# A change to a kernel

A Trainium2 kernel in raw Bass. Each change is traced through the code before it is run; then its result is given, and at the end why.

## The inputs

From the reference program:

~~~python
D_MODEL = 1024
BATCH = 1
SEQ = 256
DEPTH = 2
CHUNK = 64
D_HEAD = 64
QBLOCK = 128
ROPE_THETA = 10000.0
EPS = 1e-6
A_HEADS = 4
A_DV = 2 * D_HEAD
B_HEADS = 8
B_LOOKBACK = 8
B_BAND = (B_LOOKBACK + 1) * CHUNK
B_MAX_REL = 256
B_REL_SIZE = CHUNK + B_MAX_REL
C_HEADS = 4
C_DV = 2 * D_HEAD
N_BRANCH = 3
D_FF = 2816
A_QK = A_HEADS * 2 * D_HEAD
A_V = A_HEADS * A_DV
B_QKV = B_HEADS * D_HEAD
C_QK = C_HEADS * D_HEAD
C_V = C_HEADS * C_DV
SPLITS = (A_QK, A_QK, A_V, B_QKV, B_QKV, B_QKV, C_QK, C_QK, C_V, C_V, N_BRANCH * D_MODEL)
IN_COLS = sum(SPLITS)
DEPTH_2 = 1
GRID_W = 64
CTX_LEN = 256
D_MIX = D_MODEL
F_WIDTH = D_MIX // 4
N_FGROUPS = 4
FGROUP_DIM = F_WIDTH // N_FGROUPS
SSD_WIDTH = D_MIX - F_WIDTH
SSD_HEAD_DIM = 64
SSD_HEADS = SSD_WIDTH // SSD_HEAD_DIM
SSD_GROUPS = 4
HEADS_PER_GROUP = SSD_HEADS // SSD_GROUPS
D_STATE = 128
BC_WIDTH = SSD_GROUPS * D_STATE
CONV_DIM = SSD_WIDTH + 2 * BC_WIDTH
D_CONV = 7
CHUNK_2 = 128
XBC_OFF = F_WIDTH + SSD_WIDTH
def setup_inputs(seed=0):
    out = dict(first_inputs(seed))
    for name, value in second_inputs(seed + 1).items():
        if name != "x":
            out[name + "_2"] = value
    return out
def setup_inputs(seed=0):
    import zlib
    import numpy as np
    out = dict(_drawn_inputs(seed))
    spreads = {}
    factors = {'ffn1_norm': 3.332,
     'a_q_norm': 4.504,
     'a_k_norm': 4.52,
     'a_lambda_q1': 4.159,
     'a_subln': 4.328,
     'b_q_norm': 8.0,
     'b_k_norm': 8.0,
     'c_out_norm': 16.975,
     'ffn2_norm': 4.953,
     'b_ada_2': 13.679,
     'g_post_mix_2': 23.712,
     'g_post_ffn_2': 23.832,
     'conv_b_2': 46.529,
     'd_skip_2': 46.222,
     'g_ssd_2': 23.336,
     'a_lambda_q2': 3.685,
     'b_rel_bias': 3.731,
     'ctx_2': 8.0,
     'c_ctx_2': 7.156,
     'g_pre_mix_2': 7.481,
     'g_pre_ffn_2': 6.224,
     'a_log_2': 3.793}
    for name, (base, spread) in spreads.items():
        noise = np.random.default_rng([zlib.crc32(name.encode()), seed]).standard_normal(out[name].shape)
        drawn = base * np.exp(spread * noise) if base else spread * noise
        out[name] = __import__('jax').numpy.asarray(drawn.astype(out[name].dtype))
    for name, factor in factors.items():
        out[name] = (out[name] * factor).astype(out[name].dtype)
    return out
~~~

## The kernel

This version passes the check below. Parts that the changes do not touch are left out, as marked.

~~~python
import math
from contextlib import ExitStack
import numpy as np
import concourse.bass as bass
from concourse import mybir
F32 = mybir.dt.float32
F32R = mybir.dt.float32r
ALU = mybir.AluOpType
ACT = mybir.ActivationFunctionType
AX = mybir.AxisListType
P = 128
D = 1024
KT = D // P
S = 256
ST = S // P
DEPTH = 2
DFF = 2816
FC = DFF // P
FI = FC // 2
HD = 64
EPS = 1e-6
BLK = 16
SLAB = BLK * P
FFN_SLABS = 3 * FI
# ... lines 25 to 27 left out
NGATE = 12
BR0 = GATE0 + NGATE
WOUT0 = BR0 + 6
# ... lines 31 to 37 stand in the diff
TURN2 = WOUT20 + 3
BLOCK2_SLABS = FFN30 + FFN_SLABS
# ... lines 40 to 47 left out
LAYER_USES = [(TURN + FFN_SLABS) // 3 + (1 if s == 1 else 0) for s in range(3)]
class Section:
    def __init__(self, before, first, turn):
        self.before, self.first, self.turn = before, first, turn
    def at(self, pos, i=0):
        slot, uses = place(pos, self.turn)
        return slot, self.before[slot] + i + uses, self.first + 3 * i + pos
# ... lines 55 to 57 left out
BLOCK2 = Section([DEPTH * u for u in LAYER_USES], DEPTH * LAYER_SLABS, TURN2)
class Steps:
    def __init__(self, eng, sem):
        self.eng, self.sem, self.base, self.n = eng, sem, 0, 0
    def done(self, ins):
        self.n += 1
        ins.then_inc(self.sem, 1)
        self.eng.wait_ge(self.sem, self.base + self.n)
# ... lines 66 to 80 left out
ADA_GROUPS = 12
TAPS = 7
ROW = 64
NH = 12
NG = 4
# ... lines 86 to 98 stand in the diff
    def at(name, shape, dtype, offset):
        return nc.alloc_sbuf_tensor_at(name, shape, dtype, offset=offset)
    def sb(name, shape, dtype=F32):
# ... lines 102 to 104 left out
    raw = sb("raw", [P, 3, SLAB])
    whi = sb("whi", [P, 3, SLAB], F32R)
    wlo = sb("wlo", [P, 3, SLAB], F32R)
# ... lines 108 to 111 left out
    ident = sb("ident", [P, P])
    ones = sb("ones", [P, P])
# ... lines 114 to 118 left out
    t_gate = at("t_gate", [P, 512], F32, f0)
    t_up = at("t_up", [P, 512], F32, f0 + 2048)
    t_exp = at("t_exp", [P, 512], F32, f0 + 4096)
    t_hid = at("t_hid", [P, 512], F32, f0 + 6144)
# ... lines 123 to 128 left out
    gate_sig = sb("gate_sig", [P, 3 * KT, S])
# ... lines 130 to 144 left out
    tmp = sb("tmp", [P, 2, 1024])
# ... lines 146 to 168 left out
    def over(name, shape, dtype=F32):
# ... lines 170 to 195 left out
    c_t = over("c_t", [P, NG, S])
# ... lines 197 to 203 stand in the diff
    dtT = at("dtT", [P, 512], F32, d0 + 8192)
# ... lines 205 to 210 stand in the diff
    assert spare[0] <= 229344, spare[0]
# ... lines 212 to 218 left out
    mods = part2(96).rearrange("p (m v) -> p m v", v=2)
    amix = part2(16).rearrange("p (m v) -> p m v", v=2)
    affn, gmix, gffn = part2(8), part2(8), part2(8)
    silu_c = part2(16).rearrange("p (m v) -> p m v", v=2)
    cexp = part2(16).rearrange("p (m v) -> p m v", v=2)
# ... lines 224 to 227 left out
    ps = ctx.enter_context(nc.psum_tensor("ps", [P, 8, 512], F32))
    ps_flat = ps[:, :, :].rearrange("p b n -> p (b n)")
    def sem(name):
        return ctx.enter_context(nc.semaphore(name))
    landed = [sem(f"slab_landed{s}") for s in range(3)]
    hi_done = [sem(f"slab_hi_done{s}") for s in range(3)]
    lo_done = [sem(f"slab_lo_done{s}") for s in range(3)]
    used = [sem(f"slab_used{s}") for s in range(3)]
# ... lines 236 to 238 left out
    bias_landed = sem("bias_landed")
# ... lines 240 to 277 stand in the diff
    tok_done, tok_ready = sem("tok_done"), sem("tok_ready")
# ... lines 279 to 283 left out
    NATT = 17
    TA, SA1, SA0, TB, WA, PVA, SB1, SB0, TC, WB1, PVB1, WB0, PVB0, SC, PVC, TYAB, TYC = range(NATT)
    def wait_chunk(eng, c):
        if c % 2 == 0 and c < 22:
            eng.wait_ge(proj2_done, c // 2 + 1)
        else:
            wait_slab(eng, BLOCK2, WIN20 + c // 2)
    def vec2(name):
        a, b = PC[name]
        return pc[:, a:b]
# ... lines 294 to 300 stand in the diff
        for dst, src in ((ident, "ident"), (ones, "ones"), (gains_all, "gains"), (rope_cos, "rope_cos"),
                         (rope_sin, "rope_sin"), (decay, "decay")):
# ... lines 303 to 314 stand in the diff
                for s in range(3):
                    load(sec, s, i)
            load(sec, TURN, 0)
            with sp.Fori(0, FI) as i:
                for s in range(3):
                    load(sec, TURN + 1 + s, i)
# ... lines 321 to 335 stand in the diff
        with sp.Fori(0, FI) as i:
            for s in range(3):
                load(BLOCK2, TURN2 + 1 + s, i)
        sp.wait_ge(x_final, 4)
        sp.dma_start(t["out"], xT[:, :, :]).then_inc(out_stored, 16)
        sp.wait_ge(out_stored, 16)
    @block.gpsimd
    def _(pool):
        def cut_lo(sec, pos, i):
            slot, uses, _ = sec.at(pos, i)
# ... lines 346 to 351 stand in the diff
                for s in range(3):
                    cut_lo(sec, s, i)
            cut_lo(sec, TURN, 0)
# ... lines 355 to 361 stand in the diff
        with pool.Fori(0, FI) as i:
# ... lines 363 to 365 left out
    def _(act):
        step = Steps(act, act_step)
# ... lines 368 to 380 stand in the diff
            act.activation(rsq0[:, 0:width], rsq0[:, 0:width], ACT.Exp, scale=-0.5).then_inc(rsq_ready, 1)
# ... lines 382 to 396 stand in the diff
        with act.Fori(0, DEPTH) as l:
# ... lines 398 to 417 left out
            def group(g):
# ... lines 419 to 421 left out
                for tt in range(ST):
                    ins = act.activation(group_out[g](tt), ps[:, 2 * (g % 2) + tt, :], ACT.Identity,
                                         scale=rscale[:, S + tt:S + tt + 1])
                ins.then_inc(proj_evac, 1)
            def small_rsqrt(k, width):
                act.wait_ge(stats_ready, 4 * l + k + 1)
                step.done(act.activation(small[:, 32:32 + width], small[:, 0:width], ACT.Ln))
                act.activation(small[:, 32:32 + width], small[:, 32:32 + width], ACT.Exp,
                               scale=-0.5).then_inc(stats_rsq, 1)
            def evacuate(stage, dst, banks):
                act.wait_ge(att_full, l * NATT + stage + 1)
                act.activation(dst, ps_flat[:, 2048:2048 + banks], ACT.Copy).then_inc(att_free, 1)
            def exps(k, score, keys, col):
                act.wait_ge(max_ready, 4 * l + k + 1)
                for m in range(8):
                    ins = act.activation(score[:, m, :], score[:, m, :], ACT.Exp,
                                         bias=small[:, 128 + 8 * k + m:129 + 8 * k + m],
                                         accum_out=small[:, 160 + 8 * k + m:161 + 8 * k + m])
# ... lines 440 to 447 stand in the diff
            act.activation(small[:, 226:228], small[:, 224:226], ACT.Exp).then_inc(lam_exp, 1)
# ... lines 449 to 481 left out
            evacuate(WB0, pT[:, 0:8, :], 1024)
# ... lines 483 to 489 stand in the diff
            gate_exp(7)
            evacuate(PVC, y_c[:, :, :], 1024)
# ... lines 492 to 499 left out
            act.wait_ge(att_full, l * NATT + TYAB + 1)
            act.activation(yT_hi[:, 0:8, :], ps_flat[:, 2048:4096], ACT.Copy).then_inc(yT_hi_ready, 1)
            act.wait_ge(att_full, l * NATT + TYC + 1)
            act.activation(yT_hi[:, 8:12, :], ps_flat[:, 2048:3072], ACT.Copy).then_inc(yT_hi_ready, 1)
            for q in range(6):
                cut_hi(sec, BR0 + q + 3)
            for half in range(2):
                act.wait_ge(m_ready, 2 * l + half + 1)
# ... lines 508 to 516 left out
            assert step.n == ACT_LAYER_STEPS, step.n
# ... lines 518 to 524 stand in the diff
            step.done(act.activation(rsqa[:, 0:width], var2[:, 0:width], ACT.Ln))
            act.activation(rsqa[:, 0:width], rsqa[:, 0:width], ACT.Exp, scale=-0.5).then_inc(rsq2_ready, 1)
# ... lines 527 to 542 stand in the diff
            for c in (2 * p, 2 * p + 1):
# ... lines 544 to 547 left out
            if p == 2:
                act.wait_ge(dt_abs, 1)
                act.activation(du, dabs, ACT.Exp, scale=-1.0).then_inc(dt_exp, 1)
            if p == 3:
                act.wait_ge(dt_u, 1)
                act.activation(dln, dabs, ACT.Ln).then_inc(dt_ln, 1)
        act.wait_ge(sums_done, 1)
        act.activation(tail_exp, ps[:, 6, 128:224], ACT.Exp).then_inc(tail_exp_ready, 1)
# ... lines 556 to 562 stand in the diff
            act.activation(dst, ps[:, 4 + j % 2, :].rearrange("p (t n) -> p t n", n=P), ACT.Copy).then_inc(tok_ready, 1)
# ... lines 564 to 566 left out
        for k in range(8):
# ... lines 568 to 570 left out
            for bank, dst, signal in ((6, ce, ce_exp), (4, seg, seg_exp)):
                act.activation(dst[:, k % 2, :, :, :].rearrange("p d h n -> p d (h n)"), ps[:, bank:bank + 2, 0:384],
                               ACT.Exp).then_inc(signal, 1)
# ... lines 574 to 581 left out
        for j in range(4):
            wait_slab(act, BLOCK2, WOUT20 + j)
# ... lines 584 to 593 left out
        for j in range(4):
            if j < 3:
                act.wait_ge(acc_done, 3 * 2 * DEPTH + j + 1)
            else:
                wait_slab(act, BLOCK2, FFN30 + FFN_SLABS - 1)
            act.activation(sq[:, 2 * j:2 * j + 2, :], ps[:, j, :], ACT.Square).then_inc(sq2_ready, 1)
        rsqrt2(4, S)
    @block.tensor
# ... lines 602 to 608 stand in the diff
# ... lines 609 to 622 left out
        def ffn(sec, pos0, f, n):
            def chunk_pair(pos, bank, i, first):
                slot = weights(sec, pos, i)
                for c in range(2):
                    for k in range(KT):
                        if first and c == 0 and k % 2 == 0:
                            pe.wait_ge(h_lo_ready, 4 * n + k // 2 + 1)
                        ins = block3(ps[:, bank, c * S:(c + 1) * S], slot, c * KT + k, hhi[:, k, :],
# ... lines 631 to 649 stand in the diff
# ... lines 650 to 652 left out
            with pe.Fori(2, FI) as i:
# ... lines 654 to 660 stand in the diff
                                 hid_hi[:, k, :], hid_lo[:, k, :], start=False, stop=(k == 1), skip=True)
# ... lines 662 to 667 stand in the diff
            n = 3 * l
            ffn(sec, 0, 2 * l, n)
            def group(g):
                if g >= 2:
                    pe.wait_ge(proj_evac, NGRP * l + g - 1)
                for half in range(2):
# ... lines 674 to 685 left out
                    ins.then_inc(used[slot], 1)
# ... lines 687 to 693 stand in the diff
                ins.then_inc(att_full, 1)
            def scores(k, width):
# ... lines 696 to 703 left out
            def gate_slab(k):
# ... lines 705 to 707 left out
                else:
                    pe.wait_ge(gsig_scaled, NGATE * l + k - 3)
# ... lines 710 to 714 left out
                ins.then_inc(used[slot], 1)
# ... lines 716 to 784 left out
            for j in range(2):
                for par in range(2):
                    rows = slice(64 * par, 64 * par + 64)
                    for kt in range(2):
                        width = S - kt * P
# ... lines 790 to 803 left out
# ... lines 804 to 819 stand in the diff
                    for k in range(4):
                        kk = 4 * (q // 2) + k
                        ins = block3(ps_flat[:, c:c + S], slot, mm * 4 + k, yT_hi[:, kk, :], yT_lo[:, kk, :],
                                     start=(k == 0), stop=(k == 3))
                ins.then_inc(used[slot], 1)
            for q in range(4):
# ... lines 826 to 832 left out
                ins.then_inc(used[slot], 1)
# ... lines 834 to 863 stand in the diff
                    pe.wait_ge(sq2_ready, waits[j // (count // len(waits))])
                ins = pe.matmul(ps[:, bank, 0:src.shape[2]], ones[:, :], src[:, j, :],
# ... lines 866 to 868 left out
        def projection(c):
            width = 512 if c <= 10 else S
            slot = weights(BLOCK2, WIN20 + c // 2)
            if 4 <= c:
                before = c - 4
                if before == 0:
                    pe.wait_ge(dtT_ready, 1)
                elif before <= NCONV:
                    pe.wait_ge(conv_ready, before)
                else:
                    pe.wait_ge(uz_evac, before - NCONV)
# ... lines 880 to 886 left out
            else:
                ins.then_inc(used[slot], 1)
# ... lines 889 to 1000 left out
    def _(dve):
        step = Steps(dve, dve_step)
        done = step.done
        def tt_(out, a, b, op):
            return dve.tensor_tensor(out, a, b, op)
# ... lines 1006 to 1017 left out
        def split(n, g, update):
            def low(j):
                dve.wait_ge(h_hi_ready, 4 * n + j + 1)
                tt_(hlo[:, 2 * j:2 * j + 2, :], gx[:, j % 2, :], hhi[:, 2 * j:2 * j + 2, :].bitcast(F32),
                    ALU.subtract).then_inc(h_lo_ready, 1)
# ... lines 1023 to 1045 left out
        def ffn(sec, pos0, f, scaled):
            def hidden(i):
                r2 = rscale[:, 0:S].unsqueeze(1).to_broadcast([P, 2, S])
                g2, u2 = (x[:, :].rearrange("p (a b) -> p a b", a=2) for x in (t_gate, t_up))
# ... lines 1050 to 1061 stand in the diff
                    ALU.subtract).then_inc(hid_lo_ready, 1)
            wait_slab(dve, sec, pos0 + 1)
            hidden(0)
            base, n0 = step.base, step.n
            with dve.Fori(1, FI) as i:
                step.base, step.n = base + n0 + (i - 1) * DVE_FFN_STEPS, 0
                wait_slab(dve, sec, pos0 + 3, i - 1)
# ... lines 1069 to 1074 stand in the diff
            sec = layer_section(l)
            step.base, step.n = l * DVE_LAYER_STEPS, 0
# ... lines 1077 to 1091 left out
            dve.tensor_reduce(lam_v, prod, AX.X, ALU.add).then_inc(lam_ready, 1)
# ... lines 1093 to 1144 left out
            def score_max(k, stage, score, keys, bias):
                dve.wait_ge(att_full, l * NATT + stage + 1)
                src = ps_flat[:, 2048:2048 + 8 * keys].rearrange("p (m n) -> p m n", m=8)
                if bias is None:
                    ins = dve.tensor_scalar(score, src, HD ** -0.5, None, ALU.mult)
# ... lines 1150 to 1156 stand in the diff
            score_max(0, SA1, score1[:, :, :], S, None)
# ... lines 1158 to 1185 left out
            def gate_scale(k):
                wait_slab(dve, sec, GATE0 + k)
                r2 = rscale[:, 0:S].unsqueeze(1).to_broadcast([P, 2, S])
# ... lines 1189 to 1200 stand in the diff
            gate_scale(0)
            dve.wait_ge(bias_landed, 16 * (l + 1))
            score_max(2, SB1, score1[:, :, :], S, relbias[:, :, :])
            gate_scale(1)
# ... lines 1205 to 1211 stand in the diff
            def b_out(stage, tt, r):
                dve.wait_ge(att_full, l * NATT + stage + 1)
                split_h = "p (j c d) -> p j c d"
                inv = small[:, r:r + 8].rearrange("p (c j) -> p j c", c=2).unsqueeze(3).to_broadcast([P, 4, 2, HD])
                tt_(y_b[:, tt, :].rearrange(split_h, j=4, c=2), ps[:, 4, :].rearrange(split_h, j=4, c=2),
                    inv, ALU.mult).then_inc(att_free, 1)
            gate_scale(5)
            dve.wait_ge(proj_evac, NGRP * (l + 1))
# ... lines 1220 to 1231 stand in the diff
            gate_scale(7)
            dve.wait_ge(att_full, l * NATT + SC + 1)
            for par in range(2):
                for kt in range(2):
                    width = S - kt * P
                    ins = tt_(pTC[:, par::2, kt, kt * P:S],
# ... lines 1238 to 1251 stand in the diff
            for j, (stage, a, b) in enumerate(((TYAB, 0, 8), (TYC, 8, 12))):
                dve.wait_ge(yT_hi_ready, 2 * l + j + 1)
# ... lines 1254 to 1260 stand in the diff
                part = ps_flat[:, half * 1024:(half + 1) * 1024]
                g = gate_sig[:, branch * KT + 4 * half:branch * KT + 4 * half + 4, :].rearrange("p a b -> p (a b)")
                mg = merged[:, 4 * half:4 * half + 4, :].rearrange("p a b -> p (a b)")
                if branch == 0:
# ... lines 1265 to 1271 stand in the diff
                else:
                    done(ins)
            for half in range(2):
                dve.wait_ge(m_hi_ready, 2 * l + half + 1)
# ... lines 1276 to 1288 left out
            assert step.n == DVE_LAYER_STEPS, step.n
        step.base, step.n = DEPTH * DVE_LAYER_STEPS, 0
# ... lines 1291 to 1307 stand in the diff
               .then_inc(var2_ready, 1)
            dve.wait_ge(rsq2_ready, k + 1)
# ... lines 1310 to 1316 stand in the diff
        tt_(affn, affn, vec2("g_pre_ffn"), ALU.mult)
        tt_(gmix, mods[:, 2 * KT:3 * KT, 0], vec2("g_post_mix"), ALU.mult)
        done(tt_(gffn, mods[:, 5 * KT:6 * KT, 0], vec2("g_post_ffn"), ALU.mult))
        norm2(0, 6, 512, D)
        for k in range(KT):
# ... lines 1322 to 1331 left out
            tt_(hx_lo[:, k, :], hb, hx_hi[:, k, :].bitcast(F32), ALU.subtract).then_inc(hx_lo_ready, 1)
# ... lines 1333 to 1335 left out
        half = TAPS // 2
        def conv(j):
            wait_chunk(dve, j + 1)
            if j >= 2:
                dve.wait_ge(conv_silu, j - 1)
            src = ps[:, (j + 1) % 4, :]
            dst = pre[:, j % 2, :]
            width = 512 if j < 10 else S
# ... lines 1344 to 1356 left out
            ins.then_inc(conv_ready, 1)
# ... lines 1358 to 1368 stand in the diff
        dve.tensor_copy(dtT[0:24, :], ps[0:24, 0, :]).then_inc(dtT_ready, 1)
        for j in range(NCONV):
# ... lines 1371 to 1378 left out
            if j == 4:
                dve.wait_ge(dt_exp, 1)
                dve.tensor_scalar(dabs, du, 1.0, None, ALU.add).then_inc(dt_u, 1)
            if j == 6:
# ... lines 1383 to 1392 left out
                dve.scalar_tensor_tensor(dA.rearrange("p (t n) -> p t n", n=24), dt_.rearrange("p (t n) -> p t n", n=24),
                                         -1.0, aexp.unsqueeze(1).to_broadcast([P, 4, 24]), ALU.mult, ALU.mult)\
                   .then_inc(dA_ready, 1)
# ... lines 1396 to 1404 stand in the diff
        dve.wait_ge(conv_silu, NCONV)
# ... lines 1406 to 1531 left out
def wide_slabs(w):
    return list(w.reshape(2, 4, P, 512).transpose(0, 2, 1, 3).reshape(2, P, SLAB))
# ... lines 1534 to 1548 left out
def block2_stream(a):
# ... lines 1550 to 1552 left out
# ... lines 1553 to 1559 stand in the diff
    out = {"x": a["x"][0].T.reshape(KT, P, S).transpose(1, 0, 2)}
# ... lines 1561 to 1566 stand in the diff
                                   for name in ("ffn1_norm", "mix_norm", "ffn2_norm")], axis=1)
# ... lines 1568 to 1585 left out
# ... lines 1586 to 1593 stand in the diff
    ch = 2.0 * np.pi * (np.arange(64)[:, None] * np.arange(64)[None, :] % 64) / 64
    scale = 1.0 / math.sqrt(S * 64)
# ... lines 1596 to 1623 left out
~~~

## The check

Each version is built for the chip and then run in the instruction-level simulator with its race detector on. The run must end, and the outputs must be finite and agree with the reference within bounds. A version can fail by a data race, a semaphore race, a deadlock, NaN or inf, wrong values, a read of memory that it has not written, or a refusal by the build. The simulator fills memory that was never written with NaN and refuses most reads of bytes that still belong to an earlier tile.

## Change 1, to the kernel above

~~~diff
--- before.py
+++ after.py
@@ -31,7 +31,9 @@
 FFN20 = WOUT0 + 4
 LAYER_SLABS = FFN20 + FFN_SLABS
 TURN = WOUT0 + 3
-WIN20 = 0
+ADA0 = 0
+ADA_SLABS = 24
+WIN20 = ADA0 + ADA_SLABS
 WIN2_SLABS = 12
 WOUT20 = WIN20 + WIN2_SLABS
 FFN30 = WOUT20 + 4
@@ -86,13 +88,15 @@
 XC = 6
 NCONV = 14
 AH, BH, CH = 4, 8, 4
-LOWEST = -87.0
+LOWEST = -43.0
+START = 1
 NEG = -1.0e30
 GU_PER_FFN = FI
 RB = 258
-DVE_LAYER_STEPS = 196
-DVE_FFN_STEPS = 4
-ACT_LAYER_STEPS = 7
+DVE_LAYER_STEPS = 140
+DVE_FFN_STEPS = 2
+ACT_LAYER_STEPS = 77
+ACT_FFN_STEPS = 2
 def build_program(nc, t):
     ctx = ExitStack()
     base = [16640]
@@ -197,7 +201,7 @@
     ycat = over("ycat", [P, KT, S])
     d0 = spare[0]
     xdt = over("xdt", [P, ST, 2, 768])
-    mrow = at("mrow", [2, 3, 512], F32, d0)
+    mrow = at("mrow", [4, 3, 512], F32, d0)
     h32 = at("h32", [P, 2, 512], F32, d0)
     pre = at("pre", [P, 2, 512], F32, d0)
     cex = at("cex", [P, 2, 512], F32, d0 + 4096)
@@ -205,6 +209,7 @@
     xw_c = at("xw_c", [P, 2, 2, 768], F32, d0)
     hs0 = spare[0]
     hstate = over("hstate", [P, 2, 2, 768])
+    c_halves = at("c_halves", [P, KT, P], F32R, hs0)
     zex = at("zex", [P, XC, S], F32, hs0)
     htmp = at("htmp", [P, 768], F32, hs0)
     small2 = over("small2", [P, 1368])
@@ -240,38 +245,36 @@
     out_stored = sem("out_stored")
     gx_ready, h_hi_ready, h_lo_ready, sq_ready = (sem(n) for n in ("gx_ready", "h_hi_ready", "h_lo_ready", "sq_ready"))
     ssum_done, var_ready, rsq_ready, r_ready = (sem(n) for n in ("ssum_done", "var_ready", "rsq_ready", "r_ready"))
-    gate_scaled, gu_evac, exp_ready, hid_ready, hid_hi_ready, hid_lo_ready = (
-        sem(n) for n in ("gate_scaled", "gu_evac", "exp_ready", "hid_ready", "hid_hi_ready", "hid_lo_ready"))
+    gate_scaled, gu_evac, sig_ready, hid_ready, hid_hi_ready, hid_lo_ready = (
+        sem(n) for n in ("gate_scaled", "gu_evac", "sig_ready", "hid_ready", "hid_hi_ready", "hid_lo_ready"))
     acc_done = sem("acc_done")
     x_final = sem("x_final")
     proj_evac = sem("proj_evac")
     att_full = sem("att_full")
     att_free = sem("att_free")
-    gsig_scaled, gsig_exp, gsig_done = (sem(n) for n in ("gsig_scaled", "gsig_exp", "gsig_done"))
+    gsig_scaled, gsig_done = sem("gsig_scaled"), sem("gsig_done")
     stats_ready, stats_rsq = sem("stats_ready"), sem("stats_rsq")
     qk_ready = sem("qk_ready")
     max_ready, exps_ready, w_ready, pT_ready = (sem(n) for n in ("max_ready", "exps_ready", "w_ready", "pT_ready"))
     lam_ready, lam_exp = sem("lam_ready"), sem("lam_exp")
-    cg_low, cg_exp = sem("cg_low"), sem("cg_exp")
+    cg_low, cg_sig = sem("cg_low"), sem("cg_sig")
     y_ready = sem("y_ready")
     yT_hi_ready, yT_lo_ready = sem("yT_hi_ready"), sem("yT_lo_ready")
     br_evac = sem("br_evac")
     m_ready, m_hi_ready, m_lo_ready = sem("m_ready"), sem("m_hi_ready"), sem("m_lo_ready")
     dve_step = sem("dve_step")
     act_step = sem("act_step")
-    ada_landed = [sem(f"ada_landed{s}") for s in range(3)]
-    ada_used = [sem(f"ada_used{s}") for s in range(3)]
     tables_landed = sem("tables_landed")
-    c_low, c_exp, c_ready = sem("c_low"), sem("c_exp"), sem("c_ready")
-    z_low, z_exp = sem("z_low"), sem("z_exp")
-    mrow_full, mrow_ready, mods_full = sem("mrow_full"), sem("mrow_ready"), sem("mods_full")
+    c_low, c_sig, c_ready = sem("c_low"), sem("c_sig"), sem("c_ready")
+    z_low, z_sig = sem("z_low"), sem("z_sig")
+    mrow_ready, mods_full = sem("mrow_ready"), sem("mods_full")
     sq2_ready, sum2_done, var2_ready, rsq2_ready = (sem(n) for n in ("sq2_ready", "sum2_done", "var2_ready", "rsq2_ready"))
     h32_ready, hx_hi_ready, hx_lo_ready = sem("h32_ready"), sem("hx_hi_ready"), sem("hx_lo_ready")
     proj2_done = sem("proj2_done")
     dtT_ready, dt_tok_done = sem("dtT_ready"), sem("dt_tok_done")
     dt_abs, dt_exp, dt_u, dt_ln, a_exp, dA_ready = (sem(n) for n in ("dt_abs", "dt_exp", "dt_u", "dt_ln", "a_exp", "dA_ready"))
     conv_low = sem("conv_low")
-    conv_ready, conv_exp, conv_silu = sem("conv_ready"), sem("conv_exp"), sem("conv_silu")
+    conv_ready, conv_sig, conv_silu = sem("conv_ready"), sem("conv_sig"), sem("conv_silu")
     uz_evac = sem("uz_evac")
     dft1_done, w1_ready, dft2_done, dft_ready = (sem(n) for n in ("dft1_done", "w1_ready", "dft2_done", "dft_ready"))
     sums_done, tail_exp_ready = sem("sums_done"), sem("tail_exp_ready")
@@ -294,7 +297,7 @@
     NORMS = ("x and ctx", "SSD output", "mixer output", "FFN input", "FFN output")
     def wait_slab(eng, sec, pos, i=0):
         slot, uses, _ = sec.at(pos, i)
-        eng.wait_ge(used[slot], uses + 1)
+        eng.wait_ge(used[slot], START + uses + 1)
     @block.sync
     def _(sp):
         sp.dma_start(xT[:, :, :], t["x"]).then_inc(x_landed, 16)
@@ -303,12 +306,12 @@
             sp.dma_start(dst.ap(), t[src]).then_inc(const_landed, 16)
         def load(sec, pos, i):
             slot, uses, index = sec.at(pos, i)
-            sp.wait_ge(lo_done[slot], uses)
+            sp.wait_ge(lo_done[slot], START + uses)
             sp.dma_start(raw[:, slot, :], t["w"][index]).then_inc(landed[slot], 16)
         with sp.Fori(0, DEPTH) as l:
-            sp.wait_ge(y_ready, 3 * l)
+            sp.wait_ge(y_ready, START + 3 * l)
             sp.dma_start(pv[:, :], t["pv"][l]).then_inc(pv_landed, 16)
-            sp.wait_ge(br_evac, 6 * l)
+            sp.wait_ge(br_evac, START + 6 * l)
             sp.dma_start(relbias[:, :, :], t["relbias"][l]).then_inc(bias_landed, 16)
             sec = layer_section(l)
             with sp.Fori(0, TURN // 3) as i:
@@ -321,15 +324,7 @@
         sp.wait_ge(m_ready, 2 * DEPTH)
         for dst, src in ((ctxT, "ctx"), (dft_tok, "dft_tok"), (dft_chan, "dft_chan"), (tri, "tri"), (pc, "pc")):
             sp.dma_start(dst.ap(), t[src]).then_inc(tables_landed, 16)
-        with sp.Fori(0, 2 * ADA_GROUPS // 3) as i:
-            for s in range(3):
-                sp.wait_ge(lo_done[s], BLOCK2.before[s])
-                sp.wait_ge(ada_used[s], i)
-                sp.dma_start(raw[:, s, :], t["w_ada"][3 * i + s]).then_inc(ada_landed[s], 16)
-        for s in range(3):
-            sp.wait_ge(ada_used[s], 2 * ADA_GROUPS // 3)
-            load(BLOCK2, s, 0)
-        with sp.Fori(1, TURN2 // 3) as i:
+        with sp.Fori(0, TURN2 // 3) as i:
             for s in range(3):
                 load(BLOCK2, s, i)
         load(BLOCK2, TURN2, 0)
@@ -346,6 +341,8 @@
             pool.wait_ge(hi_done[slot], uses + 1)
             pool.tensor_tensor(wlo[:, slot, :], raw[:, slot, :], whi[:, slot, :].bitcast(F32),
                                ALU.subtract).then_inc(lo_done[slot], 1)
+        for s in range(3):
+            pool.sem_inc(lo_done[s], START)
         with pool.Fori(0, DEPTH) as l:
             sec = layer_section(l)
             with pool.Fori(0, TURN // 3) as i:
@@ -355,7 +352,9 @@
             with pool.Fori(0, FI) as i:
                 for s in range(3):
                     cut_lo(sec, TURN + 1 + s, i)
-        with pool.Fori(0, TURN2 // 3) as i:
+        with pool.Fori(0, ADA_SLABS // 3) as i:
+            cut_lo(BLOCK2, 1, i)
+        with pool.Fori(ADA_SLABS // 3, TURN2 // 3) as i:
             for s in range(3):
                 cut_lo(BLOCK2, s, i)
         cut_lo(BLOCK2, TURN2, 0)
@@ -368,13 +367,17 @@
         def cut_hi(sec, pos, i=0):
             slot, uses, _ = sec.at(pos, i)
             act.wait_ge(landed[slot], 16 * (uses + 1))
-            act.wait_ge(used[slot], uses)
+            act.wait_ge(used[slot], START + uses)
             act.activation(whi[:, slot, :], raw[:, slot, :], ACT.Copy).then_inc(hi_done[slot], 1)
         def split_piece(n, j):
             act.wait_ge(gx_ready, 4 * n + j + 1)
             act.activation(hhi[:, 2 * j:2 * j + 2, :], gx[:, j % 2, :], ACT.Copy).then_inc(h_hi_ready, 1)
             act.activation(sq[:, 2 * j:2 * j + 2, :], xT[:, 2 * j:2 * j + 2, :], ACT.Square)\
                .then_inc(sq_ready, 1)
+        def sigmoid(v):
+            step.done(act.activation(v, v, ACT.Exp, scale=-1.0))
+            step.done(act.activation(v, v, ACT.Ln, bias=1.0))
+            return act.activation(v, v, ACT.Exp, scale=-1.0)
         def token_rsqrt(n, width):
             act.wait_ge(var_ready, n + 1)
             step.done(act.activation(rsq0[:, 0:width], var[:, 0:width], ACT.Ln))
@@ -382,15 +385,19 @@
         def ffn(sec, pos0, f, n):
             def hidden(i):
                 act.wait_ge(gate_scaled, f * FI + i + 1)
-                act.activation(t_exp[:, :], t_exp[:, :], ACT.Exp, scale=-1.0).then_inc(exp_ready, 1)
+                sigmoid(t_exp[:, :]).then_inc(sig_ready, 1)
                 act.wait_ge(hid_ready, f * FI + i + 1)
                 wait_slab(act, sec, pos0 + 1, i)
                 act.activation(hid_hi[:, :, :], t_hid[:, :], ACT.Copy).then_inc(hid_hi_ready, 1)
+            base, n0 = step.base, step.n
             with act.Fori(1, FI) as i:
+                step.base, step.n = base + n0 + (i - 1) * ACT_FFN_STEPS, 0
                 cut_hi(sec, pos0 + 2, i - 1)
                 cut_hi(sec, pos0 + 3, i - 1)
                 hidden(i - 1)
                 cut_hi(sec, pos0 + 4, i - 1)
+                assert step.n == ACT_FFN_STEPS, step.n
+            step.base, step.n = base, n0 + (FI - 1) * ACT_FFN_STEPS
             cut_hi(sec, pos0 + FFN_SLABS - 1)
             hidden(FI - 1)
         act.wait_ge(x_landed, 16)
@@ -440,8 +447,7 @@
                 ins.then_inc(exps_ready, 1)
             def gate_exp(k):
                 act.wait_ge(gsig_scaled, NGATE * l + k + 1)
-                g = gate_sig[:, 2 * k:2 * k + 2, :]
-                act.activation(g, g, ACT.Exp, scale=-1.0).then_inc(gsig_exp, 1)
+                sigmoid(gate_sig[:, 2 * k:2 * k + 2, :]).then_inc(gsig_done, 1)
             def gate_slab(k):
                 cut_hi(sec, GATE0 + k + 3)
             act.wait_ge(lam_ready, l + 1)
@@ -483,7 +489,7 @@
             gate_slab(6)
             gate_exp(5)
             act.wait_ge(cg_low, l + 1)
-            act.activation(tmp[:, 0, :], tmp[:, 0, :], ACT.Exp, scale=-1.0).then_inc(cg_exp, 1)
+            sigmoid(tmp[:, 0, :]).then_inc(cg_sig, 1)
             gate_slab(7)
             gate_exp(6)
             gate_slab(8)
@@ -518,7 +524,7 @@
         step.base, step.n = DEPTH * ACT_LAYER_STEPS, 0
         act.wait_ge(tables_landed, 16 * 5)
         act.wait_ge(c_low, 1)
-        act.activation(cexp, cexp, ACT.Exp, scale=-1.0).then_inc(c_exp, 1)
+        sigmoid(cexp).then_inc(c_sig, 1)
         act.activation(aexp, vec2("a_log"), ACT.Exp).then_inc(a_exp, 1)
         def rsqrt2(k, width):
             act.wait_ge(var2_ready, k + 1)
@@ -527,16 +533,19 @@
         act.activation(sq2[:, :, S:], ctxT[:, :, :], ACT.Square)
         act.wait_ge(h32_ready, 1)
         act.activation(sq2[:, :, 0:S], xT[:, :, :], ACT.Square).then_inc(sq2_ready, 1)
-        rsqrt2(0, 512)
+        with act.Fori(0, ADA_SLABS // 3) as i:
+            for s in range(3):
+                cut_hi(BLOCK2, s, i)
         for k in range(3):
             cut_hi(BLOCK2, WIN20 + k)
+        rsqrt2(0, 512)
         for k in range(KT):
             act.wait_ge(h32_ready, k + 2)
             act.activation(hx_hi[:, k, :], h32[:, k % 2, :], ACT.Copy).then_inc(hx_hi_ready, 1)
         def conv_exps(j):
             act.wait_ge(conv_low, j + 1)
             width = 512 if j < 10 else S
-            act.activation(cex[:, j % 2, 0:width], cex[:, j % 2, 0:width], ACT.Exp, scale=-1.0).then_inc(conv_exp, 1)
+            sigmoid(cex[:, j % 2, 0:width]).then_inc(conv_sig, 1)
         for p in range(WIN2_SLABS):
             wait_slab(act, BLOCK2, WIN20 + p)
             cut_hi(BLOCK2, WIN20 + p + 3)
@@ -556,7 +565,7 @@
         act.wait_ge(dft1_done, 1)
         act.activation(w1[:, :, :], ps_flat[:, 0:1024], ACT.Copy).then_inc(w1_ready, 1)
         act.wait_ge(z_low, 1)
-        act.activation(zex[:, :, :], zex[:, :, :], ACT.Exp, scale=-1.0).then_inc(z_exp, 1)
+        sigmoid(zex[:, :, :]).then_inc(z_sig, 1)
         for j in range(10):
             act.wait_ge(tok_done, j + 1)
             dst = xs_tok[:, :, j * P:(j + 1) * P] if j < XC else b_tok[:, :, (j - XC) * P:(j - XC + 1) * P]
@@ -602,7 +611,7 @@
     def _(pe):
         def weights(sec, pos, i=0):
             slot, uses, _ = sec.at(pos, i)
-            pe.wait_ge(lo_done[slot], uses + 1)
+            pe.wait_ge(lo_done[slot], START + uses + 1)
             return slot
         def block3(out, slot, b, hi, lo, start, stop, skip=False):
             w_hi, w_lo = (w[:, slot, b * P:(b + 1) * P] for w in (whi, wlo))
@@ -631,19 +640,19 @@
                                      hlo[:, k, :], start=(k == 0), stop=(k == KT - 1))
                 ins.then_inc(used[slot], 1)
             def gate_up(pos_a, pos_b, i, step_i):
-                pe.wait_ge(gu_evac, f * FI + step_i)
+                pe.wait_ge(gu_evac, START + f * FI + step_i)
                 chunk_pair(pos_a, 4, i, False)
                 chunk_pair(pos_b, 5, i, False)
             def down(pos, i, step_i, start):
                 slot = weights(sec, pos, i)
-                pe.wait_ge(hid_lo_ready, f * FI + step_i + 1)
+                pe.wait_ge(hid_lo_ready, START + f * FI + step_i + 1)
                 for k in range(2):
                     for m in range(KT):
                         ins = block3(ps[:, m // 2, (m % 2) * S:(m % 2 + 1) * S], slot, k * KT + m,
                                      hid_hi[:, k, :], hid_lo[:, k, :],
                                      start=(start and k == 0 and m % 2 == 0), stop=False, skip=True)
                 ins.then_inc(used[slot], 1)
-            pe.wait_ge(gu_evac, f * FI)
+            pe.wait_ge(gu_evac, START + f * FI)
             chunk_pair(pos0, 4, 0, True)
             if n < NF3:
                 token_sums(n, False)
@@ -654,7 +663,7 @@
                 gate_up(pos0 + 2, pos0 + 3, i - 1, i)
                 down(pos0 + 4, i - 1, i - 1, False)
             slot = weights(sec, pos0 + FFN_SLABS - 1)
-            pe.wait_ge(hid_lo_ready, f * FI + FI)
+            pe.wait_ge(hid_lo_ready, START + f * FI + FI)
             for m in range(KT):
                 for k in range(2):
                     ins = block3(ps[:, m // 2, (m % 2) * S:(m % 2 + 1) * S], slot, k * KT + m,
@@ -662,6 +671,8 @@
                 if m % 2 == 1 and m < KT - 1:
                     ins.then_inc(acc_done, 1)
             ins.then_inc(used[slot], 1)
+        for s in range(3):
+            pe.sem_inc(used[s], START)
         pe.wait_ge(const_landed, 96)
         with pe.Fori(0, DEPTH) as l:
             sec = layer_section(l)
@@ -687,7 +698,7 @@
                     if g == 0 and half == 0:
                         token_sums(n + 1, True)
             def stage(k):
-                pe.wait_ge(att_free, l * NATT + k)
+                pe.wait_ge(att_free, START + l * NATT + k)
             def transposes(k, tiles):
                 for j, tile in enumerate(tiles):
                     ins = pe.transpose(ps_flat[:, 2048 + j * P:2048 + (j + 1) * P], tile, ident[:, :])
@@ -804,16 +815,16 @@
             gate_slab(10)
             gate_slab(11)
             stage(TYAB)
-            pe.wait_ge(y_ready, 3 * l + 2)
+            pe.wait_ge(y_ready, START + 3 * l + 2)
             transposes(TYAB, [y[:, tt, c * P:(c + 1) * P] for y in (y_a, y_b) for c in range(4) for tt in range(ST)])
             stage(TYC)
-            pe.wait_ge(y_ready, 3 * l + 3)
+            pe.wait_ge(y_ready, START + 3 * l + 3)
             transposes(TYC, [y_c[:, tt, c * P:(c + 1) * P] for c in range(4) for tt in range(ST)])
             stage(NATT)
             pe.wait_ge(gsig_scaled, NGATE * l + NGATE)
             for q in range(6):
                 if q >= 2:
-                    pe.wait_ge(br_evac, 6 * l + q - 1)
+                    pe.wait_ge(br_evac, START + 6 * l + q - 1)
                 slot = weights(sec, BR0 + q)
                 for mm in range(4):
                     c = (q % 2) * 1024 + mm * S
@@ -834,30 +845,35 @@
             ffn(sec, FFN20, 2 * l + 1, n + 2)
         def ada_group(i, q):
             for half in range(2):
-                slab = 2 * q + half
-                s = slab % 3
-                pe.wait_ge(ada_landed[s], 32 * i + 16 * (slab // 3 + 1))
+                slot = weights(BLOCK2, ADA0 + 2 * q + half, 2 * i)
                 for kk in range(4):
                     k = 4 * half + kk
-                    ins = pe.matmul(ps[0:2, 4 + q, :], silu_c[:, k, :], raw[:, s, kk * 512:(kk + 1) * 512],
-                                    start=(k == 0), stop=(k == KT - 1))
-                ins.then_inc(ada_used[s], 1)
+                    for w in (whi, wlo):
+                        ins = pe.matmul(ps[:, 4 + q, :], c_halves[:, k, :], w[:, slot, kk * 512:(kk + 1) * 512],
+                                        start=(k == 0 and w is whi), stop=(k == KT - 1 and w is wlo))
+                ins.then_inc(used[slot], 1)
         def ada_transpose(i, q):
             pe.wait_ge(mrow_ready, 3 * i + q + 1)
             for j in range(4):
-                ins = pe.matmul(ps_flat[:, bass.ds(3584 + i * 24 + (8 * q + 2 * j), 2)],
-                                mrow[:, q, j * P:(j + 1) * P], ident[0:2, 0:2], start=True, stop=True)
+                ins = pe.matmul(ps_flat[:, bass.ds(i * 48 + (3584 + 16 * q + 4 * j), 4)],
+                                mrow[:, q, j * P:(j + 1) * P], ident[0:4, 0:4], start=True, stop=True)
             ins.then_inc(mods_full, 1)
         pe.wait_ge(tables_landed, 16 * 5)
         pe.wait_ge(c_ready, 1)
-        pe.wait_ge(gu_evac, 2 * DEPTH * FI)
-        with pe.Fori(0, ADA_GROUPS // 3) as i:
+        pe.wait_ge(gu_evac, START + 2 * DEPTH * FI)
+        ada_group(0, 0)
+        ada_group(0, 1)
+        ada_transpose(0, 0)
+        ada_group(0, 2)
+        ada_transpose(0, 1)
+        with pe.Fori(1, ADA_GROUPS // 3) as i:
             ada_group(i, 0)
+            ada_transpose(i - 1, 2)
             ada_group(i, 1)
             ada_transpose(i, 0)
             ada_group(i, 2)
             ada_transpose(i, 1)
-            ada_transpose(i, 2)
+        ada_transpose(ADA_GROUPS // 3 - 1, 2)
         def sums2(k, count, bank, src, waits):
             for j in range(count):
                 if j % (count // len(waits)) == 0:
@@ -1050,12 +1066,11 @@
                 done(tt_(g2, ps[:, 4, :].rearrange("p (a b) -> p a b", a=2), r2, ALU.mult))
                 dve.tensor_scalar(t_exp[:, :], t_gate[:, :], LOWEST, None, ALU.max).then_inc(gate_scaled, 1)
                 tt_(u2, ps[:, 5, :].rearrange("p (a b) -> p a b", a=2), r2, ALU.mult).then_inc(gu_evac, 1)
-                dve.wait_ge(exp_ready, f * FI + i + 1)
-                dve.wait_ge(hid_lo_ready, f * FI + i)
-                done(dve.tensor_scalar(t_exp[:, :], t_exp[:, :], 1.0, None, ALU.add))
-                done(dve.reciprocal(t_exp[:, :], t_exp[:, :]))
-                done(tt_(t_hid[:, :], t_gate[:, :], t_exp[:, :], ALU.mult))
-                tt_(t_hid[:, :], t_hid[:, :], t_up[:, :], ALU.mult).then_inc(hid_ready, 1)
+                dve.wait_ge(gu_evac, START + f * FI + i + 1)
+                done(tt_(t_up[:, :], t_up[:, :], t_gate[:, :], ALU.mult))
+                dve.wait_ge(sig_ready, f * FI + i + 1)
+                dve.wait_ge(hid_lo_ready, START + f * FI + i)
+                tt_(t_hid[:, :], t_up[:, :], t_exp[:, :], ALU.mult).then_inc(hid_ready, 1)
                 dve.wait_ge(hid_hi_ready, f * FI + i + 1)
                 tt_(hid_lo[:, :, :].rearrange("p a b -> p (a b)"), t_hid[:, :],
                     hid_hi[:, :, :].rearrange("p a b -> p (a b)").bitcast(F32),
@@ -1069,6 +1084,8 @@
                 hidden(i)
                 assert step.n == DVE_FFN_STEPS, step.n
             step.base, step.n = base, n0 + (FI - 1) * DVE_FFN_STEPS
+        for starting in (y_ready, br_evac, gu_evac, att_free, hid_lo_ready):
+            dve.sem_inc(starting, START)
         dve.wait_ge(const_landed, 96)
         dve.wait_ge(x_landed, 16)
         with dve.Fori(0, DEPTH) as l:
@@ -1150,7 +1167,7 @@
                 else:
                     ins = dve.scalar_tensor_tensor(score, src, HD ** -0.5, bias, ALU.mult, ALU.add)
                 ins.then_inc(att_free, 1)
-                dve.wait_ge(att_free, l * NATT + stage + 1)
+                dve.wait_ge(att_free, START + l * NATT + stage + 1)
                 done(dve.memset(score[0:64, :, keys - 64:keys], NEG))
                 dve.tensor_reduce(small[:, 128 + 8 * k:136 + 8 * k], score, AX.X, ALU.max,
                                   negate=True).then_inc(max_ready, 1)
@@ -1189,12 +1206,7 @@
                 g = gate_sig[:, 2 * k:2 * k + 2, :]
                 done(tt_(g, ps[:, (k + 2) % 4, :].rearrange("p (a b) -> p a b", a=2), r2, ALU.mult))
                 dve.tensor_scalar(g, g, LOWEST, None, ALU.max).then_inc(gsig_scaled, 1)
-            def gate_finish(k0, k1):
-                dve.wait_ge(gsig_exp, NGATE * l + k1)
-                g = gate_sig[:, 2 * k0:2 * k1, :].rearrange("p a b -> p (a b)")
-                done(dve.tensor_scalar(g, g, 1.0, None, ALU.add))
-                done(dve.reciprocal(g, g))
-            dve.wait_ge(att_free, l * NATT + PVA + 1)
+            dve.wait_ge(att_free, START + l * NATT + PVA + 1)
             head_out(2, y_a[:, :, :])
             ya4 = y_a[:, :, :].rearrange("p t (h d) -> p (t h) d", d=P)
             tt_(ya4, ya4, vec("subln").unsqueeze(1).to_broadcast([P, 8, P]), ALU.mult).then_inc(y_ready, 1)
@@ -1205,7 +1217,6 @@
             score_max(3, SB0, score0[:, :, :], P, relbias[:, :, P:S])
             gate_scale(2)
             gate_scale(3)
-            gate_finish(0, 2)
             gate_scale(4)
             dve.wait_ge(exps_ready, 4 * l + 4)
             done(dve.reciprocal(small[:, 208:224], small[:, 176:192]))
@@ -1220,12 +1231,9 @@
             dve.tensor_scalar(tmp[:, 0, :], gC[:, :, :].rearrange("p t n -> p (t n)"), LOWEST, None, ALU.max)\
                .then_inc(cg_low, 1)
             b_out(PVB1, 1, 208)
-            gate_finish(2, 5)
             gate_scale(6)
             b_out(PVB0, 0, 216)
-            dve.wait_ge(cg_exp, l + 1)
-            done(dve.tensor_scalar(tmp[:, 0, :], tmp[:, 0, :], 1.0, None, ALU.add))
-            done(dve.reciprocal(tmp[:, 0, :], tmp[:, 0, :]))
+            dve.wait_ge(cg_sig, l + 1)
             gflat = gC[:, :, :].rearrange("p t n -> p (t n)")
             done(tt_(gflat, gflat, tmp[:, 0, :], ALU.mult))
             dve.sem_inc(y_ready, 1)
@@ -1238,14 +1246,12 @@
                               ps[:, 4 + 2 * par + kt, 0:2 * width].rearrange("p (j n) -> p j n", j=2),
                               decay[:, par::2, 0:width], ALU.mult)
             ins.then_inc(att_free, 1)
-            gate_finish(5, 7)
             gate_scale(8)
-            dve.wait_ge(att_free, l * NATT + PVC + 1)
+            dve.wait_ge(att_free, START + l * NATT + PVC + 1)
             head_out(3, y_c[:, :, :])
             co = vec("c_out").unsqueeze(1).to_broadcast([P, ST, 512])
             done(tt_(y_c[:, :, :], y_c[:, :, :], co, ALU.mult))
             tt_(y_c[:, :, :], y_c[:, :, :], gC[:, :, :], ALU.mult).then_inc(y_ready, 1)
-            gate_finish(7, 9)
             gate_scale(9)
             gate_scale(10)
             gate_scale(11)
@@ -1254,7 +1260,7 @@
                 tt_(yT_lo[:, a:b, :].rearrange("p a b -> p (a b)"), ps_flat[:, 2048:2048 + (b - a) * S],
                     yT_hi[:, a:b, :].rearrange("p a b -> p (a b)").bitcast(F32), ALU.subtract)\
                     .then_inc(att_free, 1)
-            gate_finish(9, 12)
+            dve.wait_ge(gsig_done, NGATE * (l + 1))
             for q in range(6):
                 branch, half = q // 2, q % 2
                 wait_slab(dve, sec, BR0 + q)
@@ -1265,7 +1271,7 @@
                     tt_(mg, part, g, ALU.mult).then_inc(br_evac, 1)
                     continue
                 tt_(g, part, g, ALU.mult).then_inc(br_evac, 1)
-                dve.wait_ge(br_evac, 6 * l + q + 1)
+                dve.wait_ge(br_evac, START + 6 * l + q + 1)
                 ins = tt_(mg, mg, g, ALU.add)
                 if branch == 2:
                     ins.then_inc(m_ready, 1)
@@ -1291,17 +1297,34 @@
         dve.wait_ge(tables_landed, 16 * 5)
         cv = vec2("c").rearrange("p (m v) -> p m v", v=2)
         dve.tensor_scalar(cexp, cv, LOWEST, None, ALU.max).then_inc(c_low, 1)
-        dve.wait_ge(c_exp, 1)
-        done(dve.tensor_scalar(cexp, cexp, 1.0, None, ALU.add))
-        done(dve.reciprocal(cexp, cexp))
-        tt_(silu_c, cv, cexp, ALU.mult).then_inc(c_ready, 1)
+        dve.wait_ge(c_sig, 1)
+        done(tt_(silu_c, cv, cexp, ALU.mult))
+        done(dve.memset(c_halves[:, :, :], 0.0))
+        done(dve.tensor_copy(c_halves[:, :, 0:2], silu_c))
+        tt_(c_halves[:, :, 2:4], silu_c, c_halves[:, :, 0:2].bitcast(F32), ALU.subtract).then_inc(c_ready, 1)
         dve.sem_inc(h32_ready, 1)
-        with dve.Fori(0, ADA_GROUPS // 3) as i:
-            for q in range(3):
-                dve.wait_ge(ada_used[(2 * q + 1) % 3], 2 * i + (2 * q + 1) // 3 + 1)
-                if q == 0:
-                    dve.wait_ge(mods_full, 3 * i)
-                dve.tensor_copy(mrow[:, q, :], ps[0:2, 4 + q, :]).then_inc(mrow_ready, 1)
+        def ada_lo(i, slab):
+            slot, uses, _ = BLOCK2.at(ADA0 + slab, 2 * i)
+            dve.wait_ge(hi_done[slot], uses + 1)
+            tt_(wlo[:, slot, :], raw[:, slot, :], whi[:, slot, :].bitcast(F32), ALU.subtract).then_inc(lo_done[slot], 1)
+        def ada_row(i, q):
+            wait_slab(dve, BLOCK2, ADA0 + 2 * q + 1, 2 * i)
+            dve.tensor_copy(mrow[:, q, :], ps[0:4, 4 + q, :]).then_inc(mrow_ready, 1)
+        ada_lo(0, 0)
+        ada_lo(0, 2)
+        ada_lo(0, 3)
+        ada_row(0, 0)
+        ada_lo(0, 5)
+        ada_row(0, 1)
+        with dve.Fori(1, ADA_GROUPS // 3) as i:
+            ada_lo(i, 0)
+            ada_lo(i, 2)
+            ada_row(i - 1, 2)
+            ada_lo(i, 3)
+            ada_row(i, 0)
+            ada_lo(i, 5)
+            ada_row(i, 1)
+        ada_row(ADA_GROUPS // 3 - 1, 2)
         def norm2(k, bank, width, channels):
             dve.wait_ge(sum2_done, k + 1)
             dve.tensor_scalar(var2[:, 0:width], ps[:, bank, 0:width], 1.0 / channels, EPS, ALU.mult, ALU.add)\
@@ -1310,7 +1333,9 @@
             done(newton(var2[:, 0:width], rsqa[:, 0:width], rsqb[:, 0:width], r2[:, 0:width]))
         dve.wait_ge(mods_full, ADA_GROUPS)
         b_ada = vec2("b_ada").unsqueeze(2).to_broadcast([P, 6 * KT, 2])
-        done(tt_(mods, ps[:, 7, 0:96].rearrange("p (m v) -> p m v", v=2), b_ada, ALU.add))
+        rows_t = ps[:, 7, 0:192].rearrange("p (m v) -> p m v", v=4)
+        done(tt_(mods, rows_t[:, :, 0:2], b_ada, ALU.add))
+        done(tt_(mods, rows_t[:, :, 2:4], mods, ALU.add))
         done(dve.tensor_scalar(amix, mods[:, KT:2 * KT, :], 1.0, None, ALU.add))
         tt_(amix, amix, vec2("g_pre_mix").unsqueeze(2).to_broadcast([P, KT, 2]), ALU.mult)
         done(dve.tensor_scalar(affn, mods[:, 4 * KT:5 * KT, 0], 1.0, None, ALU.add))
@@ -1358,11 +1383,9 @@
             dve.wait_ge(conv_ready, j + 1)
             dve.tensor_scalar(cex[:, j % 2, 0:width], dst[:, 0:width], LOWEST, None, ALU.max).then_inc(conv_low, 1)
         def conv_finish(j):
-            dve.wait_ge(conv_exp, j + 1)
+            dve.wait_ge(conv_sig, j + 1)
             width = 512 if j < 10 else S
             e = cex[:, j % 2, 0:width]
-            done(dve.tensor_scalar(e, e, 1.0, None, ALU.add))
-            done(dve.reciprocal(e, e))
             dst = xs_t[:, j, :] if j < XC else b_t[:, j - XC, :] if j < 10 else c_t[:, j - 10, :]
             tt_(dst, pre[:, j % 2, 0:width], e, ALU.mult).then_inc(conv_silu, 1)
         wait_chunk(dve, 0)
@@ -1396,9 +1419,7 @@
         conv_finish(NCONV - 1)
         dve.wait_ge(uz_evac, 8)
         dve.tensor_scalar(zex[:, :, :], ycat[:, 2:, :], LOWEST, None, ALU.max).then_inc(z_low, 1)
-        dve.wait_ge(z_exp, 1)
-        done(dve.tensor_scalar(zex[:, :, :], zex[:, :, :], 1.0, None, ALU.add))
-        done(dve.reciprocal(zex[:, :, :], zex[:, :, :]))
+        dve.wait_ge(z_sig, 1)
         done(tt_(ycat[:, 2:, :], ycat[:, 2:, :], zex[:, :, :], ALU.mult))
         dve.wait_ge(sums_done, 1)
         dve.wait_ge(tail_exp_ready, 1)
@@ -1553,7 +1574,7 @@
     cols = np.concatenate([dt, pad, xbc, w[:, 0:256], w[:, 256:1024], np.zeros((D, P), np.float32)], axis=1)
     out = list(slab_blocks(cols)) + list(slab_blocks(a["w_out_2"][0]))
     out += ffn_stream(a["w_gate_2"][0], a["w_up_2"][0], a["w_down_2"][0])
-    assert len(out) == BLOCK2_SLABS
+    assert len(out) == BLOCK2_SLABS - ADA_SLABS
     return out
 def lay_out(a):
     f = np.float32
@@ -1561,6 +1582,9 @@
     slabs = []
     for l in range(DEPTH):
         slabs += layer_stream(a, l)
+    ada = a["w_ada_2"][0]
+    for g in range(ADA_GROUPS):
+        slabs += wide_slabs(ada[:, 512 * g:512 * (g + 1)])
     slabs += block2_stream(a)
     out["w"] = np.stack(slabs)
     out["gains"] = np.concatenate([cols_on_partitions(a[name][l]) for l in range(DEPTH)
@@ -1586,8 +1610,6 @@
     diff = np.arange(S)[None, None, :] - np.arange(P)[:, None, None]
     out["decay"] = np.where(diff >= 0, gamma[None, :, None] ** np.maximum(diff, 0) * HD ** -0.5, 0.0).astype(f)
     out["ctx"] = a["ctx_2"][0].T.reshape(KT, P, S).transpose(1, 0, 2)
-    ada = a["w_ada_2"][0].reshape(2, 4, P, ADA_GROUPS, 512)
-    out["w_ada"] = ada.transpose(3, 0, 2, 1, 4).reshape(2 * ADA_GROUPS, P, SLAB)
     tok = 2.0 * np.pi * (np.arange(S)[:, None] * np.arange(S)[None, :] % S) / S
     table = np.stack([np.cos(tok), np.sin(tok)])
     out["dft_tok"] = table.reshape(2, ST, P, S).transpose(2, 1, 0, 3).astype(f)
~~~

### Trace

1. Hunks in order.
- Constants: ADA0 = 0, ADA_SLABS = 24, WIN20 = 24; LOWEST = -43, START = 1, new step totals.
- Buffers: `mrow` becomes 4 rows; new `c_halves` at hs0.
- Semaphores: exp names become sig names; `ada_landed`, `ada_used`, `mrow_full` and `gsig_exp` go.
- START is added to waits on `used`, `lo_done`, `y_ready`, `br_evac`, `gu_evac`, `att_free` and `hid_lo_ready`, with one `sem_inc` each.
- SP: ada slabs join the main stream (raw slots 0 to 2). Pool: cuts only slot 1 during ada.
- ACT: `sigmoid` of three activations for t_exp, gate_sig, tmp, cexp, cex and zex; ada cuts; `rsqrt2(0, 512)` moved.
- PE: ada matmuls use c_halves with whi/wlo into banks 4 to 6, transposes into bank 7, software-pipelined.
- DVE: shorter hidden, `gate_finish` removed, ada_lo/ada_row, mods from four columns.
- Host: ada slabs placed before the block2 stream.

2. Slab indices. TURN2 = 24 + 12 + 3 = 39, and 39/3 = 13 whole trips, so `sp.Fori(0, TURN2 // 3)` covers positions 0 to 38. `at(ADA0 + 2q + half, 2i)` gives index first + 6i + 2q + half: i=0 covers 0 to 5, i=2 covers 12 to 17, i=3 covers 18 to 23. The body of `place` is left out, but the existing `load(sec, s, i)` loops agree with slot pos%3 and uses pos//3. The host appends layers, then 12 groups of two wide slabs, then block2. `reshape(2, 4, P, 512).transpose(0, 2, 1, 3)` puts k = 4*half + kk at kk*512, as the matmul reads it. The length assert subtracts 24. The indices close.

3. START. Is any first wait unsatisfied, or any count off by one? PE issues `pe.sem_inc(used[s], START)` before its own waits. Pool does so for lo_done, and DVE for its five before waiting on const_landed. First trip: ACT waits used >= 1, SP waits lo_done >= 1, PE waits lo_done >= 2 for a first slab, and wait_slab asks used >= 2. All match one starting unit plus completed uses. `gu_evac` for f=0 waits 1; `stage(0)` waits 1; SP's y_ready and br_evac wait 1 at l=0. The printed waits on these names are all shifted. Waits in omitted lines cannot be checked. The closing fact is that each starting increment precedes all that engine's later increments, and no wait depends circularly on one.

4. Mixed incrementers of lo_done. Pool and DVE now both increment it. Can slot 0 or 2 be met by the wrong one? DVE handles ada positions 0, 2, 3, 5 (slots 0, 2, 0, 2); Pool handles positions 1 and 4 (slot 1). For the next slab of a slot, ACT's `cut_hi` waits used >= START+uses, which PE raises only after its lo_done wait, and ada_lo or cut_lo waits for that hi_done. Hence increments to one slot are chained: Pool's last layer use, DVE's eight ada uses, then Pool from `Fori(ADA_SLABS // 3, ...)` = 8. No two are concurrent.

5. Ada deadlock test. DVE runs lo 0, lo 2, lo 3, row 0, lo 5, row 1. PE runs slabs 0,1, then 2,3, then transpose 0, slabs 4,5, transpose 1. Lo 3 needs hi 3, which needs slab 0 used: PE has lo 0 from DVE. PE's slab 3 needs lo 3, issued before row 0. Lo 5 needs slab 2 used, reached before transpose 0. In trip i=1, lo 6 needs slab 3 used; lo 8 needs slab 5 used, which needs transpose 0, fed by row 0 already. Row (0,2) follows; PE can do slabs 6,7 before it needs that row. Lo 9 needs slab 6 used. Trips 2 and 3 repeat with 6 more slabs, and the last row (3,2) feeds the final transpose. ACT cuts WIN slabs 24 to 26 before rsqrt2(0); they need used of 21 to 23 only, not rsq2_ready. No cycle.

6. Reuse during ada. The wait `mods_full, 3 * i` before rewriting mrow is gone. Can `ada_row(1, 0)` overwrite mrow[:,0] while transpose(0,0) reads it? Its wait is on slab 7's used, carried by a matmul issued after transposes (0,0) and (0,1). The Trainium skill's TensorE page states that MATMULs start and complete in program order, so that increment proves the earlier read finished. Row (1,2) waits for slab 11, after transpose (0,2). For PSUM, group(1,0) rewrites bank 4 after transpose(0,0) waited mrow_ready 1, signalled when the DVE read completed; banks 5 and 6 likewise by values 2 and 3. DVE reads banks 4 to 6 while transposes write bank 7, so no bank is shared concurrently.

7. Ada arithmetic. Columns 0:2 of c_halves are the high part of silu(c), 2:4 the remainder; the rest is memset to zero, so all 128 stationary columns are written before c_ready. Both weight parts accumulate with one start and one stop per bank. The transpose offset 48i + 16q + 4j equals 4m with m = 4(3i+q)+j, reaching 191. `rows_t` reads 192 columns as 48 by 4 and adds both halves plus bias. Each tensor_tensor has one PSUM input. The order memset, copy, subtract is separated by `done`. Is F32R memset legal? The page on PSUM restricts only PSUM writes; the Trainium skill does not say otherwise for SBUF, where zero is exact at any rounding.

8. c_halves bytes. 8*128*4 = 4096 B sits inside hstate's 12288 B. It is written after tables_landed and c_sig, with DVE and ACT past their layer loops. Whether PE could still read that overlay depends on omitted layout; DVE's own residual update lies in omitted lines. zex later reuses hs0 on DVE, after row waits that follow every ada matmul.

9. Sigmoid. exp(-ln(1+exp(-v))) equals 1/(1+exp(-v)). With v >= -43, exp(43) is about 4.7e18, finite; large v gives ln(1)=0 and result 1. Each in-place step is separated by `step.done`. `bias=1.0` is an immediate that the ScalarE page lists as permitted. How the builder holds that constant is not printed.

10. Step totals. FI = 11. ACT: 7 + 2*11*2 + 12*2 + 2 = 77. DVE: 196 - 2*11*2 - 5*2 - 2 = 140. In ACT's ffn, the base is restored with n0 + 20, then hidden(10) adds 2, so act_step waits stay exact across trips.

11. Hidden and gates. `gu_evac` START+f*FI+i+1 proves t_up written before t_up*t_gate; that is `done` before t_hid; sig_ready covers t_exp. The next t_up write follows hid_hi_ready, so its reader has finished. gate_finish removal takes its gsig_exp waits with it; `gsig_done, NGATE * (l + 1)` replaces them before any branch product. cg_sig, conv_sig and z_sig each precede their multiply. mrow overlaps h32, pre and cex, but h32 is written only after mods_full 12.

12. Weighing. No printed line yields a failure. The riskiest new access is rewriting mrow without mods_full, closed by `wait_slab(dve, BLOCK2, ADA0 + 2 * q + 1, 2 * i)` plus PE program-order completion. Residual doubt lies in omitted waits and in builder acceptance of the new ACT bias and F32R memset. The forecast is a pass.

Verdict before the run: it passes the check (chance of passing: 82 in 100).

### Result

The version was refused by the build.

~~~text
AssertionError: memset: ap has dtype dt.float32r, which MEMSET cannot write (the compiler back end fails NEFF generation with NCC_IXCG864, an ISA check); memset a float32 bitcast of the access pattern instead, ap.bitcast(dt.float32), which fills it with the constant's float32 bits (a float32r matmul truncates the low 12 mantissa bits of whatever the tile holds)
  line 1642, in kernel: build_program(nc, tensors)
  line 1016, in build_program: @block.vector
  line 1302, in _: done(dve.memset(c_halves[:, :, :], 0.0))
~~~

## Trying a fix

Step 7 raised this question and answered it wrongly. The message rejects `done(dve.memset(c_halves[:, :, :], 0.0))` at line 1302 because the change allocates `c_halves` as `F32R`, which MEMSET cannot write. The repair tried here zeroes the same bytes through a float32 view; no other printed memset writes an `F32R` tile.

~~~diff
--- before.py
+++ after.py
@@ -1300,5 +1300,5 @@
         dve.wait_ge(c_sig, 1)
         done(tt_(silu_c, cv, cexp, ALU.mult))
-        done(dve.memset(c_halves[:, :, :], 0.0))
+        done(dve.memset(c_halves[:, :, :].bitcast(F32), 0.0))
         done(dve.tensor_copy(c_halves[:, :, 0:2], silu_c))
         tt_(c_halves[:, :, 2:4], silu_c, c_halves[:, :, 0:2].bitcast(F32), ALU.subtract).then_inc(c_ready, 1)
~~~

The bitcast gives the memset a float32 output over the same bytes, and zero has the same bits in either type, so the refusal should go. No count or space total moves. The build stopped at this line, so later lines are untested: a check that matmul operands were written as float32r might object, and the overlays and omitted waits remain open. These leave a moderate risk. Chance of passing: 77 in 100.

The patched version passed the check.

The run confirms that the build accepts the memset through the float32 view, and that the later lines of the change pass the check with it; the patched version was not run on a chip. The patch cures the fault for the check: the same bytes are zeroed before the copy and the subtraction. It adds no wait and gives up no part of the change. No other printed place needs it.

## Why change 1 failed

The deciding rule comes from the message: MEMSET may not write a float32r access pattern, whatever the constant, and the build refuses it while the DVE instruction is being made. Before the change nothing met this rule: the ada matmuls took `silu_c[:, k, :]` and `raw` directly, with two stationary columns, so no padded float32r operand had to be zeroed.

On a chip. The build refuses this version, so no program exists and nothing reaches a chip.

The trace in hindsight. Step 7 is where the trace failed. It asked "Is F32R memset legal?" and closed with "where zero is exact at any rounding". That takes a rule not found as permission and answers a question about values, whereas the question was whether the instruction may write that dtype.

The printed code gave a warning. The other memset printed in the kernel, `done(dve.memset(score[0:64, :, keys - 64:keys], NEG))`, works on the attention scores, while the high parts whose writes are printed, such as `whi`, `hid_hi` and `yT_hi`, are filled by activations. No printed line of the passing kernel uses memset on an F32R tile, so this was a new pairing of instruction and dtype; the printed code alone does not state the rule.

Step 12's "No printed line yields a failure" is false too, since the memset line is printed and the build refuses it. The step named the F32R memset as a doubt yet ranked the rewriting of `mrow` as the riskiest access. The patched version keeps that rewriting as it was and passes.

To carry over. When a change fills a float32r tile with `memset`, whatever the constant, the output must not be a float32r access pattern; a float32 view of the tile, as the message puts it, serves; that the constant is exact in the format does not make the instruction legal.
